# A change to a kernel

A Trainium2 kernel in raw Bass. Each change is traced through the code before it is run; then its result is given, and at the end why.

## The inputs

From the reference program:

~~~python
D_MODEL = 1024
BATCH = 1
SEQ = 256
DEPTH = 2
DEC_BATCH = 8
DEC_SEQ = 1
PAST_LEN = 2048
PAGE_SIZE = 128
F32 = jnp.float32
EPS = 1e-6
CHUNK = 128
N_EVEN = (DEPTH + 1) // 2
N_ODD = DEPTH // 2
D_FF = 2816
SSD_D_INNER = 2 * D_MODEL
SSD_HEAD_DIM = 64
SSD_HEADS = SSD_D_INNER // SSD_HEAD_DIM
SSD_GROUPS = 4
SSD_D_STATE = 128
SSD_CONV = 4
SSD_CONV_CH = SSD_D_INNER + 2 * SSD_GROUPS * SSD_D_STATE
RET_HEADS = 4
RET_QK = D_MODEL
RET_V = 2 * D_MODEL
RET_DK = RET_QK // RET_HEADS
RET_DV = RET_V // RET_HEADS
ROPE_BASE = 10000.0
AB_SIZES = (SSD_D_INNER, SSD_CONV_CH, SSD_HEADS, RET_QK, RET_QK, RET_V, RET_V)
IN_AB = sum(AB_SIZES)
M_HEADS = 4
M_QK = D_MODEL // 2
M_V = D_MODEL
M_DK = M_QK // M_HEADS
M_DV = M_V // M_HEADS
C_SIZES = (M_QK, M_QK, M_V, M_HEADS, M_HEADS, M_V)
IN_C = sum(C_SIZES)
MEM_LEN = 256
X_HEADS = 4
X_HEAD_DIM = D_MODEL // X_HEADS
kernel_name = 'hybrid_ssd_retention_mlstm_macaron_step'
~~~

The reference program's inputs, by name, type and shape:

~~~text
x_prompt: float32 [1, 256, 1024]
x_sample: float32 [8, 1, 1024]
cache_mem_k: float32 [2, 8, 256, 4, 256]
cache_mem_v: float32 [2, 8, 256, 4, 256]
state_conv: float32 [1, 8, 3, 3072]
state_ssm: float32 [1, 8, 32, 64, 128]
state_ret: float32 [1, 8, 4, 256, 512]
state_mlstm_c: float32 [1, 8, 4, 128, 256]
state_mlstm_n: float32 [1, 8, 4, 128]
state_mlstm_m: float32 [1, 8, 4]
mem_prompt: float32 [1, 256, 1024]
norm_ffn1: float32 [2, 1024]
w_ffn1_in: float32 [2, 1024, 5632]
w_ffn1_out: float32 [2, 2816, 1024]
norm_mix: float32 [2, 1024]
w_in_ab: float32 [1, 1024, 11296]
ssd_conv_w: float32 [1, 4, 3072]
ssd_conv_b: float32 [1, 3072]
ssd_dt_bias: float32 [1, 32]
ssd_a_log: float32 [1, 32]
ssd_d: float32 [1, 32]
ssd_norm: float32 [1, 2048]
w_out_ab: float32 [1, 4096, 1024]
w_in_c: float32 [1, 1024, 3080]
mlstm_i_bias: float32 [1, 4]
mlstm_f_bias: float32 [1, 4]
mlstm_norm: float32 [1, 1024]
w_out_c: float32 [1, 1024, 1024]
norm_xattn: float32 [2, 1024]
norm_mem: float32 [2, 1024]
w_xq: float32 [2, 1024, 1024]
w_xkv: float32 [2, 1024, 2048]
w_xo: float32 [2, 1024, 1024]
norm_ffn2: float32 [2, 1024]
w_ffn2_in: float32 [2, 1024, 5632]
w_ffn2_out: float32 [2, 2816, 1024]
norm_final: float32 [1024]
~~~

## The kernel

This version passes the check below. Parts that the changes do not touch are left out, as marked.

~~~python
from contextlib import ExitStack
import numpy as np
import concourse.bass as bass
from concourse import mybir
F32 = mybir.dt.float32
F32R = mybir.dt.float32r
ALU = mybir.AluOpType
ACT = mybir.ActivationFunctionType
AX = mybir.AxisListType.X
P = 128
D = 1024
KD = D // P
NP = 256
NS = 8
T = NP + NS
FF = 2816
KF = FF // P
EPS = 1e-6
# ... lines 19 to 22 left out
RH, RDK, RDV = 4, 256, 512
# ... lines 24 to 28 left out
def build(nc, A, O):
    with ExitStack() as ctx:
# ... lines 31 to 33 left out
        def place(name, shape, dt=F32, at=None):
            n = int(np.prod(shape[1:])) * 4
            if at is None:
                at = top[0]
                top[0] += (n + 31) // 32 * 32
            return nc.alloc_sbuf_tensor_at(name, shape, dt, offset=at)
# ... lines 40 to 47 left out
        ones = place("ones", [P, P])
# ... lines 49 to 66 left out
        xt = place("xt", [P, 3, T])
# ... lines 68 to 70 left out
        acc = place("acc", [P, 2, T], at=gate_at)
        rstd1 = place("rstd1", [P, 1, T])
        REG = top[0]
        psum = ctx.enter_context(nc.psum_tensor("psum", [P, 8, 512], F32))
# ... lines 75 to 93 left out
        acc_done = sem_of("acc_done")
        xss_done = sem_of("xss_done")
# ... lines 96 to 98 left out
        tpa = sem_of("tpa")
# ... lines 100 to 102 left out
        stored = {"sp": sem_of("stored_sp"), "pool": sem_of("stored_pool")}
# ... lines 104 to 106 left out
        stores = {"sp": 0, "pool": 0}
        tot = dict(nx=0, xq=0, xacc=0, chunk=0, use=0, ffn=0, gate=0, stores=0, sq=0, grp=0, app=0, xt=0, tp=0)
        def link(eng, which, ins):
            count[which] += 1
            ins.then_inc(order[which], 1)
            eng.wait_ge(order[which], count[which])
        def store(eng, which, out, src):
            stores[which] += 16
            eng.dma_start(out, src).then_inc(stored[which], 16)
        stages = []
        class Stage:
            def sp(S, e): pass
            def pe(S, e): pass
            def act(S, e): pass
            def dve(S, e): pass
            def pool(S, e): pass
        def walk(eng, n, fn, last=0, first=0):
# ... lines 124 to 142 left out
        class Linear(Stage):
            def __init__(S, W, n, kt, tiles, parts, rhs, ready=None, act=None, dve=None, cpu=1, cols=T, turned=False, per=0, kwise=None, pool=None, hooks=None, early=False, ahead=None, straight=False, mid=None, kready=None, late=False):
# ... lines 145 to 163 left out
            def sp(S, e):
# ... lines 165 to 181 left out
            def pe(S, e):
                if S.ready:
                    S.ready(e)
                def mul(i, r):
                    c, half, par = S.c0 + r, r % S.cpu, (S.use0 + r // S.cpu) % 2
                    in_halves = isinstance(i, int) and c == 0
                    e.wait_ge(*((first_half, 2) if in_halves else (lo_done, i * 4 + (c + 1))))
                    if half == 0:
                        e.wait_ge(bank_free, i * (4 // S.cpu) + (S.use0 + r // S.cpu + 1))
# ... lines 191 to 210 left out
                    for t in range(S.tiles):
                        out = psum[:, 2 * par + t, 0:S.cols]
                        for k in range(S.kt):
                            kk = k if isinstance(S.rhs, list) else half * S.kt + k
                            first, final = half == 0 and k == 0, half == S.cpu - 1 and k == S.kt - 1
                            if S.turned:
# ... lines 217 to 219 left out
                                m = e.matmul(out, al, wh[:, k, :], start=False, stop=final)
                            else:
# ... lines 222 to 224 left out
                                m = e.matmul(out, b, hi[:, kk, 0:S.cols], start=False, stop=final)
# ... lines 226 to 230 left out
                walk(e, S.n, mul, first=max([0 if S.kwise is None else 1] + [l + 1 for l in (*S.hooks, *S.ahead, *S.mid)]))
            def evict(S, e, fn, which, i, r):
                if fn is None or r % S.cpu != S.cpu - 1:
                    return
                e.wait_ge(chunk_done, i * 4 + (S.c0 + r + SLOTS + 1))
                u = r // S.cpu
                fn(e, i * (4 // S.cpu) + u, (S.use0 + u) % 2, i * (4 // S.cpu) + (S.use0 + u))
            def both(S, e, split, fn, which):
# ... lines 239 to 250 left out
                walk(e, S.n, step, last=min(S.n, LEAD), first=S.n - min(S.n, LEAD) if S.straight else min(S.n - min(S.n, LEAD), max([0] + [l + 1 for l in (*S.hooks, *S.ahead, *S.mid)])))
# ... lines 252 to 271 left out
            def dve(S, e):
                S.base = count["lin"]
                S.both(e, Linear.split_lo, S.edve, "dve")
                count["lin"] = S.base + S.per * (S.n // S.cpu)
# ... lines 276 to 307 left out
        def residual(W, n, kt, tiles, parts, rhs, scale, gcol, ready=None, cpu=1, hooks=None, by_token=False, kwise=None, final=None, kready=None):
# ... lines 309 to 321 left out
            def act(e, l, par, use):
                if final:
                    e.wait_ge(bank_free, use + 3)
                    final(l)
# ... lines 326 to 330 left out
            def dve(e, l, par, use):
                ps = psum[:, 2 * par:2 * par + tiles, 0:T]
                xs = x[:, l * tiles:(l + 1) * tiles, :]
                if by_token:
                    part = ht[:, par:par + 1, :]
                    link(e, "dve", e.scalar_tensor_tensor(out=part, in0=ps, scalar=scale, in1=rstd1[:, :, :], op0=ALU.mult, op1=ALU.mult))
                    e.tensor_tensor(xs, xs, part, ALU.add).then_inc(bank_free, 1)
                else:
                    e.scalar_tensor_tensor(out=xs, in0=ps, scalar=scale, in1=xs, op0=ALU.mult, op1=ALU.add).then_inc(bank_free, 1)
# ... lines 340 to 344 left out
            def pool(S, e):
                e.wait_ge(bank_free, u0 + 2)
                e.memset(acc[:, :, :], 0.0).then_inc(acc_done, 1)
                def add(i, r):
                    if r % cpu != cpu - 1:
                        return
                    u = r // cpu
                    l = i * (4 // cpu) + u
                    par = (S.use0 + u) % 2
                    at = slice(0, 2) if tiles == 2 else slice(par, par + 1)
                    e.wait_ge(bank_free, i * (4 // cpu) + (S.use0 + u + 3))
                    e.wait_ge(acc_done, l + (a0 + 1))
                    xs = x[:, bass.ds(l * tiles, tiles), :]
# ... lines 358 to 364 stand in the diff
                e.tensor_scalar(dst[:, bass.ds(l * 2, 2), :], psum[:, 2 * par:2 * par + 2, 0:n], scale, None,
                                ALU.mult).then_inc(bank_free, 1)
            return dve
        rstd_two = rstd1[:, :, :].to_broadcast([P, 2, T])
        def scaled_out(dst, scale=1.0):
            def dve(e, l, par, use):
                e.scalar_tensor_tensor(out=dst[:, bass.ds(l * 2, 2), :], in0=psum[:, 2 * par:2 * par + 2, 0:T], scalar=scale, in1=rstd_two,
                                       op0=ALU.mult, op1=ALU.mult).then_inc(bank_free, 1)
            return dve
        class Stat(Stage):
            def __init__(S, src, groups, g, out, wait=None, n=T):
                S.src, S.groups, S.g, S.out, S.wait, S.n = src, groups, g, out, wait, n
                S.q0, S.g0 = tot["sq"], tot["grp"]
                tot["sq"] += groups * g
                tot["grp"] += groups
                stages.append(S)
            def act(S, e):
                for t in range(S.groups * S.g):
# ... lines 383 to 386 left out
                    nc.scalar.activation(sq[:, t % 2, 0:S.n], S.src[:, t, 0:S.n], ACT.Square).then_inc(sq_ready, 1)
# ... lines 388 to 391 left out
            def pe(S, e):
                for t in range(S.groups * S.g):
# ... lines 394 to 399 left out
                    e.matmul(psum[:, SSB, 0:S.n], ones[:, :], sq[:, t % 2, 0:S.n], start=t % S.g == 0,
                             stop=t % S.g == S.g - 1).then_inc(ss_done, 1)
            def dve(S, e):
                for G in range(S.groups):
                    e.wait_ge(sd_done, S.g0 + G + 1)
                    e.reciprocal(S.out[:, G, 0:S.n], S.out[:, G, 0:S.n]).then_inc(rstd_done, 1)
        class Apply(Stage):
            def __init__(S, src, groups, g, rs, gcol, hi, lo, n=T, wait=None, out=None, groups_done=None):
                S.src, S.g, S.rs, S.gcol, S.hi, S.lo, S.n, S.tiles = src, g, rs, gcol, hi, lo, n, groups * g
                S.a0, S.x0, S.rgrp, S.wait, S.out = tot["app"], tot["xt"], tot["grp"] if groups_done is None else groups_done, wait, out
                if out is None:
                    tot["app"] += S.tiles
                    tot["xt"] += S.tiles
                stages.append(S)
            def scale(S, e, t):
# ... lines 415 to 417 left out
                else:
                    if S.a0 + t >= 3:
                        e.wait_ge(xn_ready, S.a0 + t - 2)
                    dst = xt[:, (S.x0 + t) % 3, 0:S.n]
# ... lines 422 to 425 left out
            def sub(S, e, t):
                e.wait_ge(xh_done, S.a0 + t + 1)
                e.tensor_tensor(S.lo[:, t, 0:S.n], xt[:, (S.x0 + t) % 3, 0:S.n], S.hi[:, t, 0:S.n].bitcast(F32),
                                ALU.subtract).then_inc(xn_ready, 1)
            def dve(S, e):
# ... lines 431 to 433 left out
                for t in range(S.tiles):
                    ins = S.scale(e, t)
                    if S.out is not None:
                        link(e, "dve", ins)
# ... lines 438 to 443 left out
            def act(S, e):
                if S.out is not None:
                    return
                for t in range(S.tiles):
                    e.wait_ge(xt_done, S.x0 + t + 1)
                    nc.scalar.activation(S.hi[:, t, 0:S.n], xt[:, (S.x0 + t) % 3, 0:S.n], ACT.Copy).then_inc(xh_done, 1)
# ... lines 450 to 452 left out
        class XStat(Stage):
            def __init__(S):
                S.n, S.acc = tot["nx"], tot["xacc"]
                stages.append(S)
            def pe(S, e):
                e.wait_ge(acc_done, S.acc)
                e.matmul(psum[:, 5, 0:T], ones[:, :], acc[:, 0, :], start=True, stop=False)
                e.matmul(psum[:, 5, 0:T], ones[:, :], acc[:, 1, :], start=False, stop=True).then_inc(xss_done, 1)
            def dve(S, e):
                e.wait_ge(xsd_done, S.n)
                e.reciprocal(rstd1[:, 0, :], rstd1[:, 0, :]).then_inc(xrs_done, 1)
                e.wait_ge(xrs_done, S.n)
            def act(S, e):
                e.wait_ge(xss_done, S.n)
                nc.scalar.activation(rstd1[:, 0, :], psum[:, 5, 0:T], ACT.Sqrt, scale=1.0 / D, bias=eps).then_inc(xsd_done, 1)
# ... lines 468 to 472 left out
        class Turn(Stage):
            def __init__(S, items, ready=None, act_ready=None, dve_ready=None):
                S.items, S.ready, S.ar, S.dr = items, ready, act_ready, dve_ready
                S.n0 = tot["tp"]
                tot["tp"] += len(items)
                stages.append(S)
            def pe(S, e):
                if S.ready:
                    S.ready(e)
                for j, (pieces, _) in enumerate(S.items):
                    n = S.n0 + j
                    if n >= 2:
                        e.wait_ge(tpd if n % 2 else tpa, n // 2)
# ... lines 486 to 488 left out
            def run(S, e, par):
                if (S.ar, S.dr)[par]:
                    (S.ar, S.dr)[par](e)
                for j, (_, evict) in enumerate(S.items):
                    n = S.n0 + j
                    if n % 2 == par:
                        e.wait_ge(tp_done, n + 1)
                        evict(e, psum[:, 6 + par, :], par).then_inc(tpd if par else tpa, 1)
            def act(S, e): S.run(e, 0)
            def dve(S, e): S.run(e, 1)
# ... lines 499 to 504 left out
        def turned():
            n = tot["tp"]
            def w(e):
                e.wait_ge(tpa, (n + 1) // 2)
# ... lines 509 to 524 left out
        class Head(Stage):
            n0, a0 = tot["tp"], tot["app"]
            def sp(S, e):
                src = A["x_prompt"].rearrange("o (b p) d -> p (o b) d", p=P)
                for half in range(2):
                    c = slice(half * 512, (half + 1) * 512)
                    e.dma_start(xtok[:, :, c], src[:, :, c]).then_inc(x_in[half], 16)
            def pool(S, e):
# ... lines 533 to 536 left out
                e.memset(ones[:, :], 1.0).then_inc(ones_set, 1)
# ... lines 538 to 546 left out
            def pe(S, e):
# ... lines 548 to 553 left out
                for k0 in range(0, KD, 2):
                    n = 2 + k0 // 2
                    e.wait_ge(x_in[k0 // 4], 16)
                    e.wait_ge(tpd if n % 2 else tpa, n // 2)
# ... lines 558 to 570 left out
            def act(S, e):
# ... lines 572 to 576 left out
                half = KD * P
                e.wait_ge(tp_done, 1)
                nc.scalar.activation(g1[:, 0:16], psum[:, 6, 0:16], ACT.Copy).then_inc(tpa, 1)
                e.wait_ge(tp_done, 3)
                nc.scalar.activation(x[:, 0:2, 0:NP], psum[:, 6, :].rearrange("p (k n) -> p k n", k=2), ACT.Copy).then_inc(tpa, 1)
                e.wait_ge(tpa, 2)
# ... lines 583 to 587 left out
                nc.scalar.activation(x[:, 4:6, 0:NP], psum[:, 6, :].rearrange("p (k n) -> p k n", k=2), ACT.Copy).then_inc(tpa, 1)
                e.wait_ge(landed[0], 32)
                nc.scalar.activation(whi[:, 0, 0:half], raw[:, 0, 0:half], ACT.Copy).then_inc(first_half, 1)
                e.wait_ge(tpa, 3)
                S.high(e, 4)
                nc.scalar.activation(whi[:, 0, half:2 * half], raw[:, 0, half:2 * half], ACT.Copy).then_inc(hi_done, 1)
# ... lines 594 to 596 left out
                for b in range(2):
                    nc.scalar.activation(xsq[:, :], xtok[:, b, :], ACT.Square, accum_out=rtok[:, b:b + 1]).then_inc(tok, 1)
                    e.wait_ge(tok, b + 1)
                nc.scalar.activation(xsq[0:NS, :], xstok[:, :], ACT.Square, accum_out=rtok[0:NS, 2:3]).then_inc(tok, 1)
# ... lines 601 to 603 left out
                nc.scalar.activation(rtok[0:NS, 2:3], rtok[0:NS, 2:3], ACT.Sqrt, scale=1.0 / D, bias=cols[0:NS, 61:62]).then_inc(tok, 1)
            def dve(S, e):
                half = KD * P
# ... lines 607 to 616 left out
                e.tensor_tensor(wlo[:, 0, 0:half], raw[:, 0, 0:half], whi[:, 0, 0:half].bitcast(F32), ALU.subtract).then_inc(first_half, 1)
# ... lines 618 to 631 left out
            def pe(S, e):
                e.wait_ge(tok, 5)
                for b in range(2):
                    e.matmul(psum[:, SSB, b * P:(b + 1) * P], rtok[:, b:b + 1].to_broadcast([P, P]), ident[:, :], start=True, stop=True)
                e.matmul(psum[:, SSB, NP:T], rtok[0:NS, 2:3].to_broadcast([NS, P]), ident[0:NS, 0:NS], start=True, stop=True).then_inc(tok, 1)
        class HeadRstd(Stage):
            def dve(S, e):
                e.wait_ge(tok, 6)
                link(e, "dve", e.tensor_copy(rstd1[:, 0, :], psum[:, SSB, 0:T]))
        class Gains(Stage):
            def __init__(S):
                S.t = turned()
                stages.append(S)
            def act(S, e):
                S.t(e)
            def dve(S, e):
                S.t(e)
# ... lines 649 to 655 left out
        class Rows40(Stage):
            def __init__(S, src, dst, tiles, bank0, ready):
                S.src, S.dst, S.n, S.bank0, S.ready = src, dst, tiles // 4, bank0, ready
                S.r0 = tot["rows"]
                tot["rows"] += S.n
# ... lines 661 to 674 left out
            def dve(S, e):
                for j in range(S.n):
                    e.wait_ge(rows_hi, S.r0 + j + 1)
                    d = S.dst[32:40, j * 512:(j + 1) * 512]
                    e.tensor_tensor(d, psum[32:40, S.bank0 + j % 2, :], d.bitcast(F32), ALU.subtract).then_inc(rows_lo, 1)
# ... lines 680 to 705 left out
                def dve(S, e):
                    for q, n in kept:
                        e.wait_ge(q, n)
# ... lines 709 to 712 left out
                def pe(S, e):
                    e.wait_ge(h_ready, f0 + KF + 2)
# ... lines 715 to 748 left out
        def mixer_ab():
            W = A["w_in_ab"][0]
# ... lines 751 to 787 left out
            hist_turn = behind(lambda: Turn([([(crow[:, t * P:(t + 1) * P], 24, P, (t - t0) * 24) for t in range(t0, t0 + 12)],
                   lambda e, bank, par, t0=t0: mv(e, par, hist[:, t0:t0 + 12, :], bank[:, 0:288].rearrange("p (t q) -> p t q", t=12)))
# ... lines 790 to 803 left out
            def conv_taps(e, l, par):
                e.wait_ge(conv_own, l + 1)
                n = 0
                for j in (2, 1, 0):
                    for q in range(2):
# ... lines 809 to 813 left out
                        e.scalar_tensor_tensor(out=a, in0=(sg, ht)[par][:, q, 0:NP - d], scalar=w_conv(j, l, q),
                                               in1=a, op0=ALU.mult, op1=ALU.add).then_inc(conv_seq, 1)
# ... lines 816 to 828 left out
            class ConvSilu(Stage):
                def __init__(S, l):
                    S.l = l
# ... lines 832 to 835 left out
            class TurnX(Stage):
                def __init__(S, l):
                    S.l = l
# ... lines 839 to 851 left out
            ut_turn = [behind(lambda: Turn([([(utail[:, t, :], P, 11, (t - t0) * P) for t in range(t0, t0 + 4)],
                       lambda e, bank, par, t0=t0: mv(e, par, ctok[:, t0 * P:(t0 + 4) * P], bank[0:11, :]))], ready=at_least(conv_own, t0 // 2 + 2)))
# ... lines 854 to 865 left out
                def dve(S, e):
                    e.wait_ge(d_in, 1)
                    e.tensor_copy(cols[0:32, 40:44:2], psum[0:32, 5, 0:2])
                    e.tensor_copy(cols[:, 0:16], psum[:, 5, 2:18]).then_inc(d_in, 1)
                    e.wait_ge(d_in, 2)
            class Select(Stage):
                def dve(S, e):
                    e.tensor_tensor(sel[:, :], ident[0:40, 0:NS], ident[0:40, 32:40], ALU.add).then_inc(sel_done, 1)
                    e.tensor_tensor(sum2, ident[0:16, 0:8], ident[0:16, 8:16], ALU.add)
                    link(e, "dve", e.tensor_tensor(ones3[:, :], ident[0:96, 0:32], ident[0:96, 32:64], ALU.add))
                    e.tensor_tensor(pick[:, :], ones3[:, :], ident[0:96, 64:96], ALU.add).then_inc(sel_done, 1)
            class RotScale(Stage):
                def dve(S, e):
                    e.wait_ge(consts, CONSTS)
                    link(e, "dve", e.tensor_tensor(rot[:, :, :], rot[:, :, :], rstd1[:, :, :].to_broadcast([P, 4, T]), ALU.mult))
# ... lines 881 to 884 left out
            def dt_dve(e, l, par, use):
                link(e, "dve", e.tensor_tensor(rw[:, 1, :], psum[0:32, 2 * par, 0:T], rstd1[0:32, 0, :], ALU.mult))
                e.tensor_scalar(rw[:, 0, :], rw[:, 1, :], cols[0:32, 40:41], None, ALU.add).then_inc(bank_free, 1)
# ... lines 888 to 895 left out
            class ConvEnd(Stage):
                def dve(S, e):
# ... lines 898 to 900 left out
                    for j in range(3):
                        w = g2[:, j * CT:(j + 1) * CT].unsqueeze(2).to_broadcast([P, CT, NS])
                        link(e, "dve", e.tensor_tensor(jh[:, :, :], hist[:, :, j:24:3], w, ALU.mult))
                        e.tensor_tensor(v, v, jh[:, :, :], ALU.add).then_inc(conv_seq, 1)
# ... lines 905 to 998 left out
            class SSDStart(Stage):
                def pe(S, e):
                    tm_ready(e)
                    e.wait_ge(xbc_ready, 13)
                    for g in range(4):
                        if g == 3:
                            e.wait_ge(dte_ready, 1)
                        B, C = xbc[:, 16 + g, :], xbc[:, 20 + g, :]
                        e.matmul(psum[:, 4 + g, 0:NP], B[:, 0:P], C[:, 0:NP], start=True, stop=True)
                        e.matmul(psum[:, 4 + g, NP:NP + P], B[:, P:NP], C[:, P:NP], start=True, stop=True).then_inc(cb_done, 1)
                def dve(S, e):
                    e.wait_ge(stored["pool"], 48)
                    e.wait_ge(consts, CONSTS + 16)
                    for g in range(4):
                        e.wait_ge(cb_done, g + 1)
                        e.tensor_tensor(CBm[:, g, :], psum[:, 4 + g, 0:384], mask[:, :], ALU.mult).then_inc(cb_ready, 1)
            class SSDState(Stage):
                def __init__(S, j4):
                    S.j4 = j4
# ... lines 1018 to 1036 left out
                def pool(S, e):
                    if S.j4 == 0:
                        tm_ready(e)
                        e.wait_ge(stored["pool"], 48)
# ... lines 1041 to 1050 left out
            class RowsThree(Stage):
                def __init__(S, rest):
                    S.rest = rest
# ... lines 1054 to 1081 left out
                def pe(S, e):
                    ssd_sums(e, 0)
            TURNS = (0, 2, 1, 3)
            class SSDHeads(Stage):
                def __init__(S, s):
                    S.s = s
# ... lines 1088 to 1147 left out
            def ssd_out_pair(e, j):
# ... lines 1149 to 1152 left out
                e.scalar_tensor_tensor(out=v, in0=v, scalar=dcol[:, j:j + 1], in1=psum[:, 6 + j % 2, 0:NP], op0=ALU.mult,
                                       op1=ALU.add).then_inc(y_out_, 1)
# ... lines 1155 to 1162 left out
                def dve(S, e):
                    for j in (14, 15):
                        ssd_out_pair(e, j)
# ... lines 1166 to 1184 left out
            for t in range(0, 16, 2):
                items.append(([(vf[:, t + q // 2, (q % 2) * P:(q % 2 + 1) * P], P, P, (q % 2) * 256 + (q // 2) * P) for q in range(4)],
                              lambda e, bank, par, t=t: mv(e, par, v_tm[:, :, t * P:(t + 2) * P], bank.rearrange("p (b n) -> p b n", b=2))))
# ... lines 1188 to 1215 left out
            class SSDSample(Stage):
                def __init__(S, u):
                    S.u = u
# ... lines 1219 to 1242 left out
                def keep(S, e, u):
                    e.wait_ge(h_new, u + 1)
                    e.dma_start(st_view(O[7], u), hb[:, u % 4, :, :]).then_inc(hb_out[u % 4], 16)
# ... lines 1246 to 1253 left out
                def dve(S, e):
                    if S.u >= 1:
                        S.update(e, S.u - 1)
                def update(S, e, u):
# ... lines 1258 to 1260 left out
                    for j in range(8):
                        v, n = hb[:, u % 4, j, :], (j // 4) * P
                        ins = e.scalar_tensor_tensor(out=v, in0=psum[:, 5 - u % 2, n:n + P], scalar=xdt[:, 8 * (u % 2) + j, b:b + 1],
# ... lines 1264 to 1266 left out
                    for j in range(8):
# ... lines 1268 to 1270 left out
                        e.tensor_tensor_reduce(jk[:, j % 4, :], hb[:, u % 4, j, :], psum[:, 5 - u % 2, c:c + P],
                                               1.0, 0.0, ALU.mult, ALU.add, ysm[:, 8 * (u % 2) + j, b:b + 1]).then_inc(hy_done, 1)
            class SSDEnd(SSDSample):
                def pool(S, e): pass
                def pe(S, e): pass
# ... lines 1276 to 1278 left out
                def dve(S, e):
                    S.update(e, 2 * NS - 1)
# ... lines 1281 to 1287 left out
            class RetScores(Stage):
                def __init__(S, h, before):
                    S.h, S.before = h, before
# ... lines 1291 to 1305 left out
            class RetValues(Stage):
                def __init__(S, n):
                    S.n = n
# ... lines 1309 to 1323 left out
            class RetState(Stage):
                def __init__(S, i, before):
                    S.i, S.before = i, before
# ... lines 1327 to 1333 left out
                def act(S, e):
# ... lines 1335 to 1340 left out
                    e.dma_start(O[8][0, 0, i // 2, (i % 2) * P:(i % 2 + 1) * P, :], rst[:, i % 2, :]).then_inc(rS_stored[i % 2], 16)
# ... lines 1342 to 1396 left out
            class RetItem(Stage):
                def __init__(S, i):
                    S.i = i
# ... lines 1400 to 1419 left out
                def keep(S, e, i):
                    e.wait_ge(s_new, i + 1)
                    e.dma_start(sv(O[9], i), sb[:, buf(i), :, :]).then_inc(s_out[buf(i)], 16)
# ... lines 1423 to 1429 left out
                def update(S, e, i):
# ... lines 1431 to 1433 left out
                    for d in range(2):
                        v = sb[:, buf(i), d, :]
                        ins = e.scalar_tensor_tensor(out=v, in0=psum[:, 6 + i % 2, :], scalar=ks[:, 2 * h + d, b:b + 1], in1=v,
                                                     op0=ALU.mult, op1=ALU.add)
                    ins.then_inc(s_new, 1)
                def dve(S, e):
                    if S.i >= 1:
                        S.update(e, S.i - 1)
            class RetLast(Stage):
                def dve(S, e):
                    RetItem(N_RET - 1).update(e, N_RET - 1)
# ... lines 1445 to 1447 left out
            def gated_late(dst, stash, q0, final, ready=None):
# ... lines 1449 to 1453 left out
                def mul(e, l, par):
                    e.wait_ge(gate_ready, l + (q0 + 1))
                    d = dst[:, 2 * l:2 * l + 2, 0:NP]
                    ins = e.tensor_tensor(d, d, (sg, ht)[par][:, :, 0:NP], ALU.mult)
# ... lines 1458 to 1468 left out
                    def dve(S, e):
                        mul(e, final - 1, (tot_use0 + final - 1) % 2)
# ... lines 1471 to 1510 left out
            class RetCopy(Stage):
                def __init__(S, h):
                    S.h = h
# ... lines 1514 to 1522 left out
            class RetOut(Stage):
                def __init__(S):
                    S.grp = tot["grp"]
# ... lines 1526 to 1535 left out
                def dve(S, e):
                    e.wait_ge(rr_turned, 1)
                    e.wait_ge(ret_tail, 1)
                    for q in range(2):
                        v = heads(r8)[:, q:RH:2, :, :]
                        ins = e.tensor_tensor(v, v, psum[:, 4 + 2 * q, 0:P].rearrange("p (h t b) -> p h t b", h=RH, b=NS)[:, q:RH:2, :, :], ALU.add)
                    ins.then_inc(ret_tail, 1)
                def act(S, e):
# ... lines 1544 to 1546 left out
                    nc.scalar.activation(sqs, r8, ACT.Square).then_inc(ret_tail, 1)
            class RetSplit(Stage):
                def pe(S, e):
                    e.wait_ge(ret_tail, 3)
                    for t in range(4):
                        m = e.matmul(psum[:, 4, 0:RH * NS], ones[:, :], heads(sqs)[:, :, t, :], start=t == 0, stop=t == 3)
                    m.then_inc(ret_tail, 1)
                def dve(S, e):
                    e.wait_ge(ret_tail, 4)
                    e.tensor_scalar(rss[:, :, :], psum[:, 4, 0:RH * NS].rearrange("p (h b) -> p h b", h=RH), 1.0 / RDV, EPS, ALU.mult, ALU.add).then_inc(ret_tail, 1)
# ... lines 1557 to 1592 left out
                def pe(S, e):
                    e.wait_ge(hy_done, 16 * NS)
# ... lines 1595 to 1625 left out
            def add_y(e, l, par, use):
                xs = x[:, l:l + 1, :]
                e.tensor_tensor(xs, xs, psum[:, 2 * par:2 * par + 1, 0:T], ALU.add).then_inc(bank_free, 1)
# ... lines 1629 to 1637 left out
        X = {n: sem_of("x_" + n) for n in ("mem_in", "score", "nmax", "exp", "prob", "pv", "oh", "ol", "qb", "kused", "smax", "sexp", "sprob",
# ... lines 1639 to 1662 left out
        class EarlyKeys(Stage):
            def __init__(S, layer, free):
                nonlocal xbuf
                if xbuf is None:
                    xbuf = cross_buffers()
                S.layer, S.free = layer, free
                stages.append(S)
# ... lines 1670 to 1673 left out
        def cross(layer):
            B = type("B", (), xbuf)
            lc = layer
            region_free = evicted()
            W = A["w_xkv"][layer]
# ... lines 1679 to 1688 left out
                def dve(S, e):
                    for q, n in kept:
                        e.wait_ge(q, n)
# ... lines 1692 to 1696 left out
            mem_turn = behind(lambda: Turn([([(B.mtok[:, q % 2, (k + q // 2) * P:(k + q // 2 + 1) * P], P, P, q * P) for q in range(4)],
                lambda e, bank, par, k=k: mv(e, par, B.mT[:, k:k + 2, :], bank.rearrange("p (k n) -> p k n", k=2))) for k in range(0, KD, 2)],
# ... lines 1699 to 1714 left out
            class SampleScores(Stage):
                def __init__(S, b):
                    S.b = b
                    S.bank = 4 + 2 * (b % 2)
# ... lines 1719 to 1752 left out
            k_turn = behind(lambda: Turn([([(B.Kf[:, k0 + q, b * P:(b + 1) * P], P, P, q * P) for q in range(4)],
                lambda e, bank, par, b=b, k0=k0: mv(e, par, B.Kt[:, b, k0 * P:(k0 + 4) * P], bank)) for b in range(2) for k0 in (0, 4)], ready=k_out))
# ... lines 1755 to 1787 left out
            class SplitValues(Stage):
                def __init__(S, b):
                    S.b = b
# ... lines 1791 to 1796 left out
                def dve(S, e):
                    b = S.b
                    e.wait_ge(X["qh"], NS * lc + b + 1)
                    e.tensor_tensor(B.vl[b // 2 % 2][:, b % 2, :, :], B.vc[b // 2 % 2][:, b % 2, :, :], B.vh[:, b % 2, :, :].bitcast(F32),
                                    ALU.subtract).then_inc(X["ql"], 1)
            class SampleValues(Stage):
                def __init__(S, b):
                    S.b = b
# ... lines 1805 to 1823 left out
                def dve(S, e):
                    e.wait_ge(X["spv"], NS * (lc + 1))
                    e.tensor_copy(B.ost[:, :, :], psum[0:16, 4:6, :]).then_inc(X["ost"], 1)
            class SampleOut(Stage):
                def pe(S, e):
                    e.wait_ge(X["ost"], lc + 1)
                    for t in range(KD):
                        m = e.matmul(psum[:, 5, t * NS:(t + 1) * NS], B.ost[:, t // 4, (t % 4) * P:(t % 4 + 1) * P], sum2, start=True, stop=True)
                    m.then_inc(X["spo"], 1)
# ... lines 1833 to 1835 left out
                def dve(S, e):
                    e.wait_ge(X["soh"], lc + 1)
                    e.tensor_tensor(B.ol[:, :, NP:T], psum[:, 5, 0:64].rearrange("p (t b) -> p t b", t=KD), B.oh[:, :, NP:T].bitcast(F32),
                                    ALU.subtract).then_inc(X["sol"], 1)
            class Scores(Stage):
                def __init__(S, h):
                    S.h = h
# ... lines 1843 to 1854 left out
                def dve(S, e):
                    for u in (2 * S.h, 2 * S.h + 1):
                        e.wait_ge(X["score"], 8 * lc + u + 1)
                        link(e, "dve", e.tensor_reduce(B.st[:, 0, u:u + 1], psum[:, 4 + u % 2, 0:MEM], AX, ALU.max))
                        e.tensor_scalar(B.st[:, 1, u:u + 1], B.st[:, 0, u:u + 1], -XD ** -0.5, None, ALU.mult).then_inc(X["nmax"], 1)
# ... lines 1860 to 1864 left out
            class Divide(Stage):
                def __init__(S, h0):
                    S.h0 = h0
# ... lines 1868 to 1873 left out
            def p_turn(h0):
                return behind(lambda: Turn([([(B.pp[:, 2 * h + lb, m * P:(m + 1) * P], P, P, m * 256 + lb * P) for m in range(2) for lb in range(2)],
                    lambda e, bank, par, h=h: mv(e, par, B.pT[:, h, :], bank)) for h in (h0, h0 + 1)], ready=at_least(X["prob"], 8 * lc + 2 * h0 + 4)))
            p_turns = [p_turn(0), p_turn(2)]
            pt_ready = turned()
            class Values(Stage):
                def __init__(S, h):
                    S.h = h
# ... lines 1882 to 1898 left out
                def dve(S, e):
                    for i in (2 * S.h, 2 * S.h + 1):
                        e.wait_ge(X["oh"], 8 * lc + i + 1)
                        e.tensor_tensor(B.ol[:, i, 0:NP], psum[:, 6 + i % 2, 0:NP], B.oh[:, i, 0:NP].bitcast(F32), ALU.subtract).then_inc(X["ol"], 1)
# ... lines 1903 to 1922 left out
        def mixer_c():
            W = A["w_in_c"][0]
# ... lines 1925 to 1994 left out
            def gates(e, l, par, use):
# ... lines 1996 to 1999 left out
                e.tensor_scalar(gr[:, 1, :], gr[:, 3, :], cols[0:4, 45:46], None, ALU.add).then_inc(bank_free, 1)
# ... lines 2001 to 2038 left out
                def pe(S, e):
                    need(e, "sexp", 1)
                    for h in range(MH):
                        m = e.matmul(psum[:, 4, h * 24:(h + 1) * 24], ident[0:4, h:h + 1].to_broadcast([4, P]), sm[:, 3:6, :].rearrange("h q b -> h (q b)"), start=True, stop=True)
                    on(m, "fi")
# ... lines 2044 to 2047 left out
                def dve(S, e):
                    need(e, "bgd", 1)
                    need(e, "qm", 1)
                    on(e.tensor_tensor(qm[:, :, 0:64:9], q[:, :, NP:T], fib[:, :, 0:NS], ALU.mult), "qm")
            class Scores(Stage):
                def __init__(S, h):
                    S.h = h
# ... lines 2055 to 2091 left out
            class TurnK(Stage):
                def __init__(S, j):
                    S.j = j
# ... lines 2095 to 2121 left out
                def pe(S, e):
                    need(e, "qn", 1)
                    need(e, "qkm", 4)
                    on(e.matmul(psum[:, 4, 0:64], ones[:, :], qn[:, :, :, :].rearrange("p j b h -> p (j b h)"), start=True, stop=True), "dns")
# ... lines 2126 to 2135 left out
                def pe(S, e):
                    need(e, "rden", 2)
                    on(e.transpose(psum[0:32, 4, 0:P], nT[:, :, :].rearrange("p b h -> p (b h)"), ident[:, :]), "nt")
# ... lines 2139 to 2144 left out
            class TurnV(Stage):
                def __init__(S, h):
                    S.h = h
# ... lines 2148 to 2165 left out
            class RowsV(Stage):
                def __init__(S, h, before):
                    S.h, S.before = h, before
                    S.r0 = tot["rows"]
                    tot["rows"] += 1
# ... lines 2171 to 2181 left out
                def dve(S, e):
                    e.wait_ge(rows_hi, S.r0 + 1)
                    d = vsr[32:40, S.h * 256:(S.h + 1) * 256]
                    e.tensor_tensor(d, psum[32:40, 6, 0:256], d.bitcast(F32), ALU.subtract).then_inc(rows_lo, 1)
            class Values(Stage):
                def __init__(S, h, before):
                    S.h, S.before = h, before
# ... lines 2189 to 2214 left out
            class State(Stage):
                def __init__(S, h, before):
                    S.h, S.before = h, before
# ... lines 2218 to 2238 left out
            class Read(Stage):
                def __init__(S, p):
                    S.p = p
# ... lines 2242 to 2258 left out
            class Update(Stage):
                def __init__(S, p, before=None):
                    S.p, S.before = p, before
# ... lines 2262 to 2272 left out
                def dve(S, e):
# ... lines 2274 to 2276 left out
                    for i in range(2):
                        b = 2 * (p % 4) + i
                        c = cb[:, p % NB, i, :]
                        ins = e.scalar_tensor_tensor(out=c, in0=psum[:, 6, i * 256:(i + 1) * 256], scalar=ki[:, h, b:b + 1], in1=c, op0=ALU.mult, op1=ALU.add)
                    on(ins, "cnew")
                def keep(S, e, p):
                    need(e, "cnew", p + 1)
                    e.dma_start(cview(O[11], p), cb[:, p % NB, :, :]).then_inc(cout[p % NB], 16)
# ... lines 2285 to 2295 left out
            tot["stores"] += 80
            pending.extend([(stored["pool"], tot["stores"])] + [(c, n + m) for c, n, m in zip(cout, base, moved)])
# ... lines 2298 to 2301 left out
            class RowsOut(Stage):
                def dve(S, e):
                    need(e, "cused", PAIRS)
                    for r in (slice(64, 72), slice(96, 104)):
                        ins = e.tensor_copy(rrow[r, :], psum[r, 5, :])
                    on(ins, "tail")
            class ColsOut(Stage):
# ... lines 2309 to 2319 left out
                def dve(S, e):
                    go = lambda ins: link(e, "dve", ins)
                    go(e.tensor_tensor(vs4, vs4, by_hi(qkb[:, :, :]), ALU.mult))
                    need(e, "tail", 3)
                    for j in range(2):
                        o = vs4[:, j:MH:2, :, :]
                        ins = e.tensor_tensor(o, o, psum[:, 4 + 3 * j, 0:64].rearrange("p (h i b) -> p h i b", h=MH, i=2)[:, j:MH:2, :, :], ALU.add)
                    go(ins)
                    on(e.tensor_tensor(vs4, vs4, by_hi(dn[:, :, :]), ALU.mult), "tail")
                def act(S, e):
                    need(e, "tail", 4)
                    on(nc.scalar.activation(sqs, vs, ACT.Square), "tail")
            class ColsNorm(Stage):
                def pe(S, e):
                    need(e, "tail", 5)
                    for i in range(2):
                        m = e.matmul(psum[:, 4, 0:32], ones[:, :], sqs[:, i:8:2, :], start=i == 0, stop=i == 1)
                    on(m, "tail")
                def dve(S, e):
                    go = lambda ins: link(e, "dve", ins)
                    go(e.tensor_tensor(vs, vs, g1[:, G_M:G_M + 8].unsqueeze(2).to_broadcast([P, 8, NS]), ALU.mult))
                    need(e, "tail", 6)
                    on(e.tensor_scalar(rss[:, :, :], psum[:, 4, 0:32].rearrange("p (h b) -> p h b", h=MH), 1.0 / MDV, EPS, ALU.mult, ALU.add), "tail")
# ... lines 2343 to 2345 left out
                def act(S, e):
                    need(e, "tail", 7)
                    on(nc.scalar.activation(rss[:, :, :], rss[:, :, :], ACT.Sqrt), "tail")
                    nc.scalar.activation(cols[:, 58:59], ones[:, 0:1], ACT.Sigmoid)
            class ColsSplit(Stage):
                def __init__(S, last):
                    S.t, S.n, S.gates = (slice(6, 8), 11, 4) if last else (slice(0, 6), 8, 3)
# ... lines 2353 to 2361 left out
            class Hold(Stage):
                def __init__(S, wait):
                    S.wait = wait
                def pe(S, e):
                    S.wait(e)
# ... lines 2367 to 2376 left out
            turns = behind(lambda: Turn([([(nrow[:, :], 32, P, 0)], lambda e, bank, par: mv(e, par, nT[:, :, :], bank[:, 0:32].rearrange("p (b h) -> p b h", b=NS))),
                                         ([(src, 4, P, j * 4) for j, src in enumerate((gr[:, 5, 0:P], gr[:, 5, P:NP], gr[:, 1, 0:P], gr[:, 1, P:NP]))],
                                          lambda e, bank, par: mv(e, par, gcs[:, :, :], bank[:, 0:16].rearrange("p (j h) -> p j h", j=4)))],
# ... lines 2380 to 2390 left out
            for h in range(MH):
                t2 = slice(2 * h, 2 * h + 2)
                stats.append(behind(lambda: Stat(v[:, t2, :], 1, 2, rstd4[:, h:h + 1, :], lambda e, t, h=h: need(e, "hh", h + 1) if t == 0 else None, n=NP)))
            stats_out = at_least(sd_done, g0 + 4)
            for h in range(MH):
                t2 = slice(2 * h, 2 * h + 2)
                norms.append(behind(lambda: Apply(v[:, t2, :], 1, 2, rstd4[:, h:h + 1, :], G_M + 2 * h, None, None, n=NP, out=v[:, t2, :], groups_done=g0 + h + 1)))
            v_split = tot["app"]
            for h in range(MH):
                t2 = slice(2 * h, 2 * h + 2)
                splits.append(behind(lambda: Apply(v[:, t2, :], 2, 1, so[:, t2, :], None, oh[:, t2, :], ol[:, t2, :], n=NP, wait=at_least(gate_ready, q_gate + h + 1),
# ... lines 2402 to 2421 left out
                [hold[3]] + stats[3] + [RD[15], UP[12], RowsOut()],
                norms[3] + [UP[13], ColsOut()] + splits[1],
                [UP[14], ColsNorm()] + splits[2] + [ColsSplit(False)],
                [UP[15]]]
            Linear(W, 4, KD, 2, by_cols(W, 1024), (xnh, xnl), dve=scaled_out(v), mid={c: slots[2 * c] for c in range(4)}, hooks={c: slots[2 * c + 1] for c in range(4)})
            Linear(W, 4, KD, 2, by_cols(W, 2056), (xnh, xnl), act=open_gate, dve=scale_gate, mid={c: slots[8 + 2 * c] for c in range(4)},
                   hooks={c: slots[9 + 2 * c] + (splits[3] + [ColsSplit(True)] if c == 3 else []) for c in range(4)})
            Wo = A["w_out_c"][0]
            EarlyKeys(1, lambda e: [e.wait_ge(c, n + m) for c, n, m in zip(cout, base, moved)] and None)
            residual(Wo, 4, KD, 2, by_cols(Wo, 0), (oh, ol), 1.0, G_X + 8, ready=needs("tail", 11), kwise=v_split, kready={6: needs("tail", 14)})
        y_at = H_at + 2 * KF * T * 4
        yT = place("yT", [P, KD, T], at=y_at)
# ... lines 2434 to 2478 stand in the diff
                stages.append(S)
            def act(S, e):
                e.wait_ge(tp_done, S.t0 + KD)
                e.wait_ge(xrs_done, S.n)
# ... lines 2483 to 2488 stand in the diff
                    e.tensor_scalar(ytok[:, 1, half * 512:(half + 1) * 512], psum[:, y_bank(1, half), :], rstdc[:, 1:2], None, ALU.mult).then_inc(tpd, 1)
                e.tensor_scalar(ystok[:, 512:1024], psum[0:NS, y_bank(2, 1), :], rstdc[0:NS, 2:3], None, ALU.mult).then_inc(tpd, 1)
            def sp(S, e):
# ... lines 2492 to 2499 stand in the diff
                e.wait_ge(tpd, d + 3)
                store(e, "sp", O[1].rearrange("b o d -> (b o) d"), ystok[:, :])
        for layer in range(2):
            last = layer == 1
            ffn(layer, A["w_ffn1_in"][layer], A["w_ffn1_out"][layer], G_MIX + 8 * layer, first=layer == 0)
            (mixer_ab if layer == 0 else mixer_c)()
# ... lines 2506 to 2513 stand in the diff
        def _(pe):
            for s in stages:
                s.pe(pe)
        @block.scalar
        def _(act):
            for s in stages:
                s.act(act)
        @block.vector
        def _(dve):
            for s in stages:
                s.dve(dve)
        @block.gpsimd
        def _(pool):
            for s in stages:
                s.pool(pool)
        @block.sync
        def _(sp):
# ... lines 2531 to 2536 stand in the diff
OUTS = [(1, NP, D), (NS, 1, D), (2, 1, MEM, XH, XD), (2, 1, MEM, XH, XD), (1, 1, 3, CONV_CH), (1, NS, 3, CONV_CH),
        (1, 1, SSD_HEADS, SSD_P, SSD_N), (1, NS, SSD_HEADS, SSD_P, SSD_N), (1, 1, RH, RDK, RDV), (1, NS, RH, RDK, RDV),
        (1, 1, MH, MDK, MDV), (1, NS, MH, MDK, MDV), (1, 1, MH, MDK), (1, NS, MH, MDK), (1, 1, MH), (1, NS, MH)]
PAST_LEN = 2048
def constants():
    s, t = np.arange(P)[:, None], np.arange(P)[None, :]
    upper = (s <= t).astype(np.float32)
    mask = np.concatenate([upper, np.ones((P, P), np.float32), upper], 1)
    half = RDK // 2
    inv = np.exp(np.float32(-np.log(10000.0)) * np.arange(half, dtype=np.float32) / np.float32(half)).astype(np.float32)
    pos = np.concatenate([np.arange(NP), np.full(NS, PAST_LEN)]).astype(np.float32)
    ang = (inv[:, None] * pos[None, :]).astype(np.float64)
# ... lines 2549 to 2555 left out
def kernel(**inputs):
# ... lines 2557 to 2564 left out
    O = [nc.dram_tensor(f"out_{i}", shape, F32, kind="ExternalOutput").ap() for i, shape in enumerate(OUTS)]
    build(nc, A, O)
    r = run_bass_kernel_spmd(nc, [arrays], core_ids=[0])
    return tuple(r.results[0][f"out_{i}"] for i in range(len(OUTS)))
~~~

## The check

Each version is built for the chip and then run in the instruction-level simulator with its race detector on. The run must end, and the outputs must be finite and agree with the reference within bounds. A version can fail by a data race, a semaphore race, a deadlock, NaN or inf, wrong values, a read of memory that it has not written, or a refusal by the build. The simulator fills memory that was never written with NaN and refuses most reads of bytes that still belong to an earlier tile.

## Change 1, to the kernel above

~~~diff
--- before.py
+++ after.py
@@ -358,7 +358,7 @@
                     e.tensor_tensor(sq[:, at, :], xs, xs, ALU.mult).then_inc(xs_ready, 1)
                     e.wait_ge(xs_ready, l + (q0 + 1))
                     e.tensor_tensor(acc[:, at, :], acc[:, at, :], sq[:, at, :], ALU.add).then_inc(acc_done, 1)
-                walk(e, S.n, add)
+                walk(e, S.n, add, last=cpu if final else 0)
             return Linear(W, n, kt, tiles, parts, rhs, ready=ready, act=act, dve=dve, cpu=cpu, pool=pool, hooks=hooks, straight=True, kwise=kwise, kready=kready)
         def copy_out(dst, scale=1.0, n=T):
             def dve(e, l, par, use):
@@ -2434,45 +2434,62 @@
         ytok = place("ytok", [P, 2, D], at=y_at + 8448)
         ystok = place("ystok", [NS, D], at=y_at + 8448 + 8192)
         rstdc = place("rstdc", [P, 4], at=y_at + 8448 + 12288)
+        rstdp = place("rstdp", [P, 4], at=y_at + 8448 + 12320)
         y_scaled = sem_of("y_scaled")
         y_bank = lambda part, half: (4 + half, 6 + half, 1 + 2 * half)[part]
         def scale_y(t):
+            if t == KD - 1:
+                nc.scalar.activation(xt[:, 0, :], x[:, t, :], ACT.Square).then_inc(y_scaled, 1)
             nc.scalar.activation(yT[:, t, :], x[:, t, :], ACT.Copy, scale=g1[:, G_FIN + t:G_FIN + t + 1]).then_inc(y_scaled, 1)
         class TurnY(Stage):
             def __init__(S, t):
                 S.t = t
             def pe(S, e):
                 t, c = S.t, slice(S.t % 4 * P, (S.t % 4 + 1) * P)
-                e.wait_ge(y_scaled, t + 1)
+                e.wait_ge(y_scaled, t + 1 + (t == KD - 1))
                 for b in range(2):
                     e.transpose(psum[:, y_bank(b, t // 4), c], yT[:, t, b * P:(b + 1) * P], ident[:, :])
                 e.transpose(psum[0:NS, y_bank(2, t // 4), c], yT[:, t, NP:T], ident[:, :]).then_inc(tp_done, 1)
         class RootTable(Stage):
             def act(S, e):
                 nc.scalar.activation(cols[:, 58:59], ones[:, 0:1], ACT.Sqrt)
+        LAST = ((0, slice(0, P)), (1, slice(P, NP)), (2, slice(NP, T)))
         class LastNorm(Stage):
             def __init__(S):
                 S.n, S.acc, S.bank = tot["nx"], tot["xacc"], 2 * (tot["use"] % 2)
-                stages.append(S)
-            def pe(S, e):
-                e.wait_ge(acc_done, S.acc)
-                for b, s in ((0, slice(0, P)), (1, slice(P, NP)), (2, slice(NP, T))):
-                    o = psum[0:s.stop - s.start, S.bank, b:b + 1]
-                    e.matmul(o, acc[:, 0, s], ones[:, 0:1], start=True, stop=False)
-                    m = e.matmul(o, acc[:, 1, s], ones[:, 0:1], start=False, stop=True)
-                m.then_inc(xss_done, 1)
             def dve(S, e):
-                e.wait_ge(xss_done, S.n)
-                e.tensor_scalar(rstdc[:, 0:2], psum[:, S.bank, 0:2], 1.0 / D, EPS, ALU.mult, ALU.add)
-                e.tensor_scalar(rstdc[0:NS, 2:3], psum[0:NS, S.bank, 2:3], 1.0 / D, EPS, ALU.mult, ALU.add).then_inc(y_scaled, 1)
+                e.wait_ge(xss_done, S.n + 1)
+                e.scalar_tensor_tensor(out=rstdc[:, 0:2], in0=psum[:, S.bank, 8:10], scalar=1.0 / D, in1=rstdp[:, 0:2], op0=ALU.mult, op1=ALU.add)
+                e.scalar_tensor_tensor(out=rstdc[0:NS, 2:3], in0=psum[0:NS, S.bank, 10:11], scalar=1.0 / D, in1=rstdp[0:NS, 2:3], op0=ALU.mult,
+                                       op1=ALU.add).then_inc(y_scaled, 1)
                 e.wait_ge(xsd_done, S.n)
                 e.reciprocal(rstdc[:, 0:2], rstdc[:, 0:2])
                 e.reciprocal(rstdc[0:NS, 2:3], rstdc[0:NS, 2:3]).then_inc(xrs_done, 1)
                 e.wait_ge(xrs_done, S.n)
             def act(S, e):
-                e.wait_ge(y_scaled, KD + 1)
+                e.wait_ge(y_scaled, KD + 2)
                 nc.scalar.activation(rstdc[:, 0:2], rstdc[:, 0:2], ACT.Sqrt)
                 nc.scalar.activation(rstdc[0:NS, 2:3], rstdc[0:NS, 2:3], ACT.Sqrt).then_inc(xsd_done, 1)
+        class LastSums(Stage):
+            def __init__(S, norm):
+                S.norm = norm
+            def pe(S, e):
+                S = S.norm
+                e.wait_ge(acc_done, S.acc - 1)
+                for b, s in LAST:
+                    o = psum[0:s.stop - s.start, S.bank, b:b + 1]
+                    e.matmul(o, acc[:, 0, s], ones[:, 0:1], start=True, stop=False)
+                    m = e.matmul(o, acc[:, 1, s], ones[:, 0:1], start=False, stop=True)
+                m.then_inc(xss_done, 1)
+                e.wait_ge(y_scaled, KD)
+                for b, s in LAST:
+                    m = e.matmul(psum[0:s.stop - s.start, S.bank, 8 + b:9 + b], xt[:, 0, s], ones[:, 0:1], start=True, stop=True)
+                m.then_inc(xss_done, 1)
+            def dve(S, e):
+                S = S.norm
+                e.wait_ge(xss_done, S.n)
+                e.tensor_scalar(rstdp[:, 0:2], psum[:, S.bank, 0:2], 1.0 / D, EPS, ALU.mult, ALU.add)
+                link(e, "dve", e.tensor_scalar(rstdp[0:NS, 2:3], psum[0:NS, S.bank, 2:3], 1.0 / D, EPS, ALU.mult, ALU.add))
         class Final(Stage):
             def __init__(S):
                 S.n, S.t0 = tot["nx"], tot["tp"]
@@ -2483,6 +2500,8 @@
                 for half in range(2):
                     nc.scalar.activation(ytok[:, 0, half * 512:(half + 1) * 512], psum[:, y_bank(0, half), :], ACT.Copy, scale=rstdc[:, 0:1]).then_inc(tpa, 1)
                 nc.scalar.activation(ystok[:, 0:512], psum[0:NS, y_bank(2, 0), :], ACT.Copy, scale=rstdc[0:NS, 2:3]).then_inc(tpa, 1)
+                e.wait_ge(tpa, (S.t0 + 1) // 2 + 2)
+                e.dma_start(O[0][0, 0:P, :], ytok[:, 0, :]).then_inc(stored["sp"], 16)
             def dve(S, e):
                 e.wait_ge(tp_done, S.t0 + KD)
                 for half in range(2):
@@ -2492,8 +2511,6 @@
                 a, d = (S.t0 + 1) // 2, S.t0 // 2
                 for half in range(2):
                     c = slice(half * 512, (half + 1) * 512)
-                    e.wait_ge(tpa, a + half + 1)
-                    store(e, "sp", O[0][0, 0:P, c], ytok[:, 0, c])
                     e.wait_ge(tpd, d + half + 1)
                     store(e, "sp", O[0][0, P:NP, c], ytok[:, 1, c])
                 e.wait_ge(tpa, a + 3)
@@ -2506,8 +2523,10 @@
             cross(layer)
             ffn(layer, A["w_ffn2_in"][layer], A["w_ffn2_out"][layer], None if last else G_FFN1 + 8, final=scale_y if last else None,
                 turns={2 * t + 3: [TurnY(t)] + ([RootTable()] if t == 5 else []) for t in range(KD - 1)} if last else {})
+        last_norm = LastNorm()
+        stages.append(LastSums(last_norm))
         stages.append(TurnY(KD - 1))
-        LastNorm()
+        stages.append(last_norm)
         Final()
         block = ctx.enter_context(nc.Block())
         @block.tensor
@@ -2531,6 +2550,8 @@
             for s in stages:
                 s.sp(sp)
             for q in stored:
+                if q == "sp":
+                    stores[q] += 16
                 if stores[q]:
                     assert q == "sp" or stores[q] == tot["stores"]
                     sp.wait_ge(stored[q], stores[q])
~~~

### Trace

1. Hunks in order.
- Pool walk of `residual`: gains `last=cpu if final else 0`; touches `acc`, `sq`, `acc_done`, `xs_ready`.
- New `rstdp`, `[P, 4]`, at `y_at + 8448 + 12320`.
- `scale_y`: at t = 7 a Square of `x[:, 7, :]` into `xt[:, 0, :]` adds one `y_scaled`; `TurnY(7)` waits for 9.
- `LastNorm`: loses its `pe`; `dve` waits `xss_done >= S.n + 1`, reads columns 8 to 10 of `S.bank` and `rstdp`; `act` waits `y_scaled >= 10`.
- `LastSums`: two groups of sums on PE, each with one `xss_done`; `dve` writes `rstdp`.
- `Final`: the store of `ytok[:, 0, :]` becomes one DMA on the scalar queue; two sync stores go; `stores["sp"]` gains 16 at the drain.
- Stage order: `LastSums`, `TurnY(7)`, `last_norm`, `Final`.

2. Pool walk. The body of `walk` is left out. In `both` it receives `last=min(S.n, LEAD)`, which reads as chunks left off the end. With that meaning, `last=cpu` leaves off one tile, l = 7. `acc_done` then ends one short of `S.acc`, and the new wait is `e.wait_ge(acc_done, S.acc - 1)`. The two agree. If the peeled chunks were still executed, tile 7 would be counted twice, but the wait value speaks for omission.

3. Bank of the sums. `S.bank = 2 * (tot["use"] % 2)` with eight uses in the residual gives the parity of l = 6, while l = 7 uses the other bank. Is the eviction of l = 6 over before PE writes? The pool add for l = 6 waits `bank_free` at `use0 + 6 + 3`, and `acc_done` follows it. That closes the reuse. The `y_bank` values are 4, 5, 6, 7, 1 and 3, so 0 or 2 is disjoint.

4. `xt[:, 0, :]`. Who used it before? `Apply` wrote it and `sub` read it on the vector engine, and `Apply.act` read it on the scalar engine, which `sub` waits for through `xh_done`, long before the matmuls of this FFN. The scalar engine waits `bank_free, use + 3`, whose increment the vector engine issues after those reads and after PE consumed their results. The shape is `[P, T]` on both sides. The input `x[:, 7, :]` is complete at that same `bank_free`. PE reads `xt` after `y_scaled >= 8`. Scalar increments are seven Copies for t = 0..6, then Square makes 8, so 8 does name the Square. `LastSums.pe` closes.

5. Values. The partial sum in columns 0 to 2 is of tiles 0 to 6; `rstdp` = sum/D + EPS. Columns 8 to 10 hold the last tile's sum, scaled by 1/D and added. Matches the former quantity. Each `start=True` clears only written-bits over the bank, not data, by the Trainium skill's PSUM page, and all earlier groups are closed by then. Arithmetic is sound. Only one operand of each `scalar_tensor_tensor` is in PSUM, so the operands are legal.

6. `rstdp` placement: `rstdc` takes 16 bytes from 12288, so 12320 is clear of it. Its writer is `LastSums.dve`, and `link` waits for the second write before `LastNorm.dve` reads. Partitions 0 to 7, column 2, are written by the second instruction. Nothing is unwritten.

7. Bank sharing inside `LastSums`. The vector engine waits `xss_done >= S.n` and reads columns 0 to 2 of `S.bank`. PE next waits `y_scaled >= 8` and writes columns 8 to 10 of the same bank. Does anything put the read before that write? `y_scaled` 8 depends on the vector engine's `bank_free` for l = 7, which precedes the read in its queue, not the read itself. No wait closes it. The Trainium skill's PSUM page says a TensorE write and a VectorE read on one bank and quadrant collide even at disjoint columns. In time, the two short reads run during a Square of 264 elements, so an actual overlap is unlikely; the bytes are disjoint. It is a missing order, possible on the chip.

8. The count of `y_scaled` at 9. Scalar: `activation(xt[:, 0, :], ...Square)` makes 8, then the Copy into `yT[:, 7, :]` adds one. Vector: `LastNorm.dve` adds one after `e.wait_ge(xss_done, S.n + 1)`. Is that increment ordered after the Copy? PE posts `xss_done` `S.n + 1` after its wait for 8, which asks only for the Square. Then the vector engine runs two small instructions and increments. Nothing on this path reads `yT` or waits for 9. So from 8, either the Copy or the vector increment can bring 9.

9. The wait that meets it. PE's next stage is `TurnY(7)` with `e.wait_ge(y_scaled, t + 1 + (t == KD - 1))`, value 9. With Square and vector increments alone the wait passes, and the transposes read `yT[:, 7, :]` before the Copy is done. Did the former order shield this? PE met `TurnY(7)` at 8 first and posted the sums afterwards, so the vector increment always came later. Moving `LastSums` in front of `TurnY(7)` removed that shield. The times are comparable: a Copy with a pointer scale over 264 elements is roughly half a microsecond, against three one-column matmuls and two short vector instructions. The order is not held by any semaphore.

10. The wait for 10 in `LastNorm.act` needs all act increments and the vector's, so it is exact. `xss_done` has a single incrementer in order, so `S.n` and `S.n + 1` are well defined. No cycle: the sums need the Square, which needs only eviction of l = 7.

11. `Final`. The scalar engine waits `tpa` at `(S.t0 + 1) // 2 + 2`, the former sync value for half 1, so both halves of `ytok[:, 0, :]` are written. The DMA adds 16 to `stored["sp"]`; the drain raises `stores["sp"]` by 16 before its wait, a total over all stores, so mixed queues do not matter there. `a + 3` for `ystok` still stands.

12. Weighing. Data flow and counts give right values in the expected timing, and no hang appears. Two orders are missing: the PSUM bank between the partial-sum read and the second sums (step 7), with disjoint bytes and well separated times; and `y_scaled` reaching 9 through either of two engines (steps 8 and 9), which holds on every schedule as an ambiguous wait. The second is the more likely report: a semaphore race at `TurnY(7)`, with the bank conflict as the next candidate.

Verdict before the run: it fails with a semaphore race (chance of passing: 14 in 100).

### Result

The version failed with a data race.

~~~text
PsumBankConflict: PSUM bank conflict (core 0): PE WRITE(psum) and the earlier DVE READ(psum) both use PSUM bank 0, partitions 0-31, and nothing orders them: the earlier instruction is DVE instruction #2252 and engine PE is only synchronized with DVE instructions through #2250.
Prior Instruction I-16518 : DVE TensorScalarPtr out=[dt.float32@rstdp_86_set+2:[[4, 8], [1, 1]]] in=[dt.float32@psum_set+2:[[4096, 8], [1, 1]], 0.0009765625, 0.000001] op0=AluOpType.mult reverse0=False op1=AluOpType.add reverse1=False apply_transpose=False is_tensor_scalar_addr=False is_scalar_tensor_tensor=False is_tensor_tensor_scan=False negate_second_output=False  update:S[dve_order]++1
Current Instruction I-10469 :  PE Matmult wait:S[y_scaled]>=8 out=[dt.float32@psum_set+8:[[4096, 128], [1, 1]]] in=[dt.float32@ones_56_set:[[128, 128], [1, 1]], dt.float32@xt_68_set:[[792, 128], [1, 128]]] start_tensor_calc=True stop_tensor_calc=True tile_size=(128, 128) tile_position=(0, 0) 
~~~

## Trying a fix

Step 7 found it: the DVE read I-16518 of `psum_set+2` (#2252) and the PE write I-10469 of `psum_set+8` share bank 0; PE knows DVE through #2250. The last tile's sums need the other bank, evicted before `y_scaled` 8. Steps 8 and 9's increment moves to `xss_done`.

~~~diff
--- before.py
+++ after.py
@@ -2460,7 +2460,7 @@
             def dve(S, e):
                 e.wait_ge(xss_done, S.n + 1)
-                e.scalar_tensor_tensor(out=rstdc[:, 0:2], in0=psum[:, S.bank, 8:10], scalar=1.0 / D, in1=rstdp[:, 0:2], op0=ALU.mult, op1=ALU.add)
-                e.scalar_tensor_tensor(out=rstdc[0:NS, 2:3], in0=psum[0:NS, S.bank, 10:11], scalar=1.0 / D, in1=rstdp[0:NS, 2:3], op0=ALU.mult,
-                                       op1=ALU.add).then_inc(y_scaled, 1)
+                e.scalar_tensor_tensor(out=rstdc[:, 0:2], in0=psum[:, 2 - S.bank, 8:10], scalar=1.0 / D, in1=rstdp[:, 0:2], op0=ALU.mult, op1=ALU.add)
+                e.scalar_tensor_tensor(out=rstdc[0:NS, 2:3], in0=psum[0:NS, 2 - S.bank, 10:11], scalar=1.0 / D, in1=rstdp[0:NS, 2:3], op0=ALU.mult,
+                                       op1=ALU.add).then_inc(xss_done, 1)
                 e.wait_ge(xsd_done, S.n)
                 e.reciprocal(rstdc[:, 0:2], rstdc[:, 0:2])
@@ -2468,5 +2468,5 @@
                 e.wait_ge(xrs_done, S.n)
             def act(S, e):
-                e.wait_ge(y_scaled, KD + 2)
+                e.wait_ge(xss_done, S.n + 2)
                 nc.scalar.activation(rstdc[:, 0:2], rstdc[:, 0:2], ACT.Sqrt)
                 nc.scalar.activation(rstdc[0:NS, 2:3], rstdc[0:NS, 2:3], ACT.Sqrt).then_inc(xsd_done, 1)
@@ -2484,5 +2484,5 @@
                 e.wait_ge(y_scaled, KD)
                 for b, s in LAST:
-                    m = e.matmul(psum[0:s.stop - s.start, S.bank, 8 + b:9 + b], xt[:, 0, s], ones[:, 0:1], start=True, stop=True)
+                    m = e.matmul(psum[0:s.stop - s.start, 2 - S.bank, 8 + b:9 + b], xt[:, 0, s], ones[:, 0:1], start=True, stop=True)
                 m.then_inc(xss_done, 1)
             def dve(S, e):
~~~

The second sums go to bank 2, whose last reader, the eviction of tile 7, comes before the Square. `y_scaled` keeps only scalar increments, so 8 and 9 name the Square and the Copy. The vector increment of `xss_done` follows its wait for `S.n + 1`, and only the scalar engine waits for `S.n + 2`. The remaining risk is in the left-out `walk`: if `last` does not omit tile 7, `acc` races or counts it twice. A pass is more likely. Chance of passing: 77 in 100.

The patched version passed the check.

The pass shows that the check finds no conflict and that the values agree within bounds, though not on a chip. The bank change cures the reported fault and keeps the early sums. The other bank was not strictly needed: a wait on PE for the vector engine's read, before the second sums, would order the pair too. Moving the vector increment to `xss_done` was never run alone, so its need is shown by code only. That `last` omits tile 7 was a guess about the left-out `walk`; the pass supports it.

## Why change 1 failed

A TensorE write and a VectorE read of one bank and quadrant need an order between them even at disjoint columns; the Trainium skill's PSUM page states the collision. Before the change there was one set of sums, read after its `xss_done`, and PE wrote that bank no more. A chip would be harmed whenever the two accesses overlap: the page gives error 1004 and mostly wrong data for the reader. Not run on a chip.

The trace in hindsight. Step 7 reached the exact pair, and step 12 misranked it. Step 7 called overlap "unlikely" because "the two short reads run during a Square". That assumes the first sums are early. They wait for `e.wait_ge(acc_done, S.acc - 1)`, which the Pool engine supplies. If Pool is late, `y_scaled` is already 8 and PE goes on to the second sums while the reads start. The order is missing on every schedule; only the overlap in time varies.

The ranking could be settled from code. The rival increment in steps 8 and 9 follows `e.wait_ge(xss_done, S.n + 1)`, which the second sums post. The conflicting PE write therefore comes before the ambiguous `y_scaled` 9 can arise.

That second fault looks real in the printed code, though no run reported it. The vector increment comes neither after PE's wait for 9 nor after the Copy that this wait counts. The patched version does not have it: the increment is on `xss_done`, and the scalar engine waits for `S.n + 2`.

To carry over. When a change adds a second matmul group to a PSUM bank and quadrant that another engine reads between the groups, look for a wait on that read before the second write, whatever the columns. With two faults found, rank first the one whose instruction the other depends on.
